# A change to a kernel

A Trainium2 kernel in raw Bass. Each change is traced through the code before it is run; then its result is given, and at the end why.

## The inputs

From the reference program:

~~~python
D_MODEL = 1024
BATCH = 1
SEQ = 2048
DEPTH = 1
DEC_BATCH = 8
DEC_SEQ = 8
PAST_LEN = 8192
PAGE_SIZE = 128
HEAD_DIM = 64
H_A = 8
Q_LORA = 384
KV_LORA = 256
QK_NOPE = 64
QK_ROPE = 32
V_HEAD = 64
H_B = 4
DILATED_PATTERNS = ((128, 1), (512, 4), (2048, 16))
WIN_MAX = 2048
ROT_DIM = HEAD_DIM // 4
H_C = 4
N_MEM = 256
MIX_A = H_A * V_HEAD
MIX_B = H_B * HEAD_DIM
MIX_C = H_C * HEAD_DIM
MIX_WIDTH = MIX_A + MIX_B + MIX_C
ROPE_THETA = 500000.0
EPS = 1e-6
Q_BLOCK = 128
ATT_SCALE = HEAD_DIM ** -0.5
MLA_SCALE = (QK_NOPE + QK_ROPE) ** -0.5
PROJ_SIZES = (Q_LORA, KV_LORA, QK_ROPE, MIX_B, MIX_B, MIX_B, MIX_C, MIX_WIDTH)
D_PROJ = sum(PROJ_SIZES)
SPLIT_POINTS = tuple(int(c) for c in np.cumsum(PROJ_SIZES)[:-1])
kernel_name = 'hymba_mla_dilated_memxattn_decode_step'
_drawn_inputs = setup_inputs
def setup_inputs(seed: int = 0) -> dict:
    key = jax.random.key(seed)
    ks = jax.random.split(key, 21)
    n_pages = PAST_LEN // PAGE_SIZE
    n_used = DEC_BATCH * n_pages
    n_pool = n_used + n_used // 4
    buf_len = min(WIN_MAX, PAST_LEN)
    def normal(k, shape, scale=1.0):
        return jax.random.normal(k, shape, jnp.float32) * scale
    def gain(k, n):
        return 1.0 + normal(k, (DEPTH, n), 0.01)
    page_table = jax.random.permutation(ks[5], n_pool)[:n_used].reshape(DEC_BATCH, n_pages).astype(jnp.int32)
    return {
        'x_prompt': normal(ks[0], (BATCH, SEQ, D_MODEL)),
        'x_sample': normal(ks[1], (DEC_BATCH, DEC_SEQ, D_MODEL)),
        'mem_prompt': normal(ks[2], (BATCH, N_MEM, D_MODEL)),
        'cache_ckv': normal(ks[3], (DEPTH, n_pool, PAGE_SIZE, KV_LORA)),
        'cache_krope': normal(ks[4], (DEPTH, n_pool, PAGE_SIZE, QK_ROPE)),
        'page_table': page_table,
        'cache_win_k': normal(ks[6], (DEPTH, DEC_BATCH, buf_len, H_B, HEAD_DIM)),
        'cache_win_v': normal(ks[7], (DEPTH, DEC_BATCH, buf_len, H_B, HEAD_DIM)),
        'cache_mem_k': normal(ks[8], (DEPTH, DEC_BATCH, N_MEM, H_C, HEAD_DIM)),
        'cache_mem_v': normal(ks[9], (DEPTH, DEC_BATCH, N_MEM, H_C, HEAD_DIM)),
        'norm_in': gain(ks[10], D_MODEL),
        'w_in': normal(ks[11], (DEPTH, D_MODEL, D_PROJ), D_MODEL ** -0.5),
        'q_a_norm': gain(ks[12], Q_LORA),
        'w_uq': normal(ks[13], (DEPTH, Q_LORA, H_A, QK_NOPE + QK_ROPE), Q_LORA ** -0.5),
        'kv_a_norm': gain(ks[14], KV_LORA),
        'w_uk': normal(ks[15], (DEPTH, KV_LORA, H_A, QK_NOPE), KV_LORA ** -0.5),
        'w_uv': normal(ks[16], (DEPTH, KV_LORA, H_A, V_HEAD), KV_LORA ** -0.5),
        'mem_norm': gain(ks[17], D_MODEL),
        'w_mem_kv': normal(ks[18], (DEPTH, D_MODEL, 2 * MIX_C), D_MODEL ** -0.5),
        'w_out': normal(ks[19], (DEPTH, MIX_WIDTH, D_MODEL), MIX_WIDTH ** -0.5),
        'norm_final': 1.0 + normal(ks[20], (D_MODEL,), 0.01),
    }
def setup_inputs(seed=0):
    import zlib
    import numpy as np
    out = dict(_drawn_inputs(seed))
    spreads = {}
    factors = {'cache_ckv': 7.248,
     'cache_krope': 8.0,
     'norm_in': 5.728,
     'q_a_norm': 8.0,
     'kv_a_norm': 5.792,
     'mem_norm': 5.769,
     'norm_final': 5.872}
    for name, (base, spread) in spreads.items():
        noise = np.random.default_rng([zlib.crc32(name.encode()), seed]).standard_normal(out[name].shape)
        drawn = base * np.exp(spread * noise) if base else spread * noise
        out[name] = jnp.asarray(drawn.astype(out[name].dtype))
    for name, factor in factors.items():
        out[name] = (out[name] * factor).astype(out[name].dtype)
    return out
~~~

## The kernel

This version passes the check below. Parts that the changes do not touch are left out, as marked.

~~~python
# ... lines 1 to 4 stand in the diff
F32 = mybir.dt.float32
F32R = mybir.dt.float32r
I32 = mybir.dt.int32
ALU = mybir.AluOpType
ACT = mybir.ActivationFunctionType
AXX = mybir.AxisListType.X
P = 128
D = 1024
DK = D // P
SEQ = 2048
NT_PROMPT = SEQ // P
DEC_B, DEC_T = 8, 8
# ... lines 17 to 19 left out
H_A, NOPE, ROPE, VH = 8, 64, 32, 64
QL, KVL = 384, 256
H_B, H_C, HD = 4, 4, 64
ROT = HD // 4
NMEM = 256
MIX_A = H_A * VH
# ... lines 26 to 29 left out
MLA_SCALE = (NOPE + ROPE) ** -0.5
NEG = -1e30
LOWEST = -3e38
CHUNKS = [(0, QL + ROPE), (QL + ROPE, KVL + 256), (QL + ROPE + KVL + 256, 512), (QL + ROPE + KVL + 256 + 512, 256)]
W_COLS = sum(n for _, n in CHUNKS)
NC = len(CHUNKS)
FB_CQ, FB_CKV, FB_QC, FB_KR, FB_QB, FB_KB, FB_N = 0, 3, 5, 7, 8, 10, 12
class Buffers:
# ... lines 38 to 40 left out
    def sb(self, name, shape, dt=F32):
        return self.stack.enter_context(self.nc.sbuf_tensor(f"{self.prefix}_{name}", shape, dt, side=self.side))
    def ps(self, name, shape):
        return self.stack.enter_context(self.nc.psum_tensor(f"{self.prefix}_{name}", shape, F32))
    def sem(self, name):
        self.sems.append(self.nc.alloc_semaphore(f"{self.prefix}_{name}"))
# ... lines 47 to 56 left out
def input_projection(nc, io, in_rms, mkT, mv):
    RAW = 3
    with ExitStack() as stack:
# ... lines 60 to 66 left out
        ident = b.sb("ident", [P, P])
# ... lines 68 to 70 left out
        rows = b.sb("rows", [P, 2, D])
# ... lines 72 to 112 left out
        def _(sp):
# ... lines 114 to 135 left out
            sp.dma_start(ident[:], io["ident"]).then_inc(consts, 16)
# ... lines 137 to 140 left out
            def store(n, u):
                sp.wait_ge(rope_done, n + 3)
                sp.wait_ge(act_evac, NC * n + 2 * NC)
                t = bass.ds(n * P, P)
                sp.dma_start(io["ckv_out"][t, :], ckv[:, u, :]).then_inc(stored, 16)
                sp.dma_start(io["kr_out"][t, :], kr[:, u, :]).then_inc(stored, 16)
                sp.dma_start(io["wk_out"][t, :].rearrange("t (h d) -> t h d", d=HD), qkb[:, u, H_B:, :]).then_inc(stored, 16)
                sp.dma_start(io["wv_out"][t, :], vb[:, u, :]).then_inc(stored, 16)
                sp.wait_ge(stored, n * 64 + 64)
                sp.sem_inc(staging_free, 1)
# ... lines 151 to 157 left out
            with sp.Fori(1, NT_PROMPT // 2) as i:
                for u in range(2):
                    load(i * 2 + u, i, u)
                    store(i * 2 + u - 2, u)
# ... lines 162 to 169 left out
        def _(pool):
            def store(n, u):
                t = bass.ds(n * P, P)
                dst = io["featT"].rearrange("(f p) t -> p f t", p=P)
                for g in range(3):
                    pool.wait_ge(tr_evac, n * 3 + g + 3)
                    if g == 1:
                        pool.dma_start(dst[:, 4:7, t], featT[:, g, 0:3, :]).then_inc(featT_stored, 16)
                        pool.dma_start(io["featT"][FB_KR * P:FB_KR * P + ROPE, t], featT[0:ROPE, g, 3, :]).then_inc(featT_stored, 16)
                    else:
                        pool.dma_start(dst[:, 4 * g:4 * g + 4, t], featT[:, g, :, :]).then_inc(featT_stored, 16)
                pool.wait_ge(featT_stored, n * 64 + 64)
                pool.sem_inc(featT_free, 3)
# ... lines 183 to 244 left out
        def _(dve):
# ... lines 246 to 252 left out
            def tile(n, u, last=False):
# ... lines 254 to 263 left out
                dve.tensor_scalar(v[:, u, 1:3], v[:, u, 1:3], EPS, None, ALU.add).then_inc(v_done, 1)
# ... lines 265 to 289 left out
                dve.tensor_tensor(y2, bt[:, 2, :, :], bt[:, 3, :, :], ALU.add).then_inc(rope_done, 1)
# ... lines 291 to 314 left out
            dve.tensor_scalar(mem_v[:], mem_ss[:], 1.0 / D, EPS, ALU.mult, ALU.add).then_inc(mem_mean, 1)
# ... lines 316 to 321 left out
        def _(pe):
# ... lines 323 to 334 left out
            def transposes(n, u):
# ... lines 336 to 338 left out
                groups = [[cq[:, u, 0:P], cq[:, u, P:2 * P], cq[:, u, 2 * P:], ckv[:, u, 0:P]],
# ... lines 340 to 385 left out
class Host:
    CH, CW = 512, 256
# ... lines 388 to 391 left out
        self.ident = self.buf[:, self.RAW:]
# ... lines 393 to 397 left out
class LatentWeights:
    CH = 512
# ... lines 400 to 415 left out
def prompt_windows_and_memory(nc, io, mkT, mv, ahead):
    REC = 256 + 2 * H_B
    NBUF, PART = 4, SEQ // 4
    with ExitStack() as stack:
# ... lines 420 to 425 left out
        ident = b.sb("ident", [P, P])
# ... lines 427 to 429 left out
        probs = b.sb("probs", [P, 2, H_B, 2 * P])
# ... lines 431 to 442 left out
        scores = b.ps("scores", [P, 2, 2, H_B // 2, 2 * P])
        turned = b.ps("turned", [P, 2, H_B, 2, HD])
        outs = b.ps("outs", [P, 4, P])
        back = b.ps("back", [P, 512])
# ... lines 447 to 465 left out
        def run(eng, slot, drain, drain_first=False, unrolled=()):
# ... lines 467 to 470 left out
            for s, seg in enumerate(SEGS):
# ... lines 472 to 478 left out
                if seg in unrolled:
                    for w in range(NBUF, NT_PROMPT):
                        slot(w, w // NBUF, w % NBUF, s, seg, list(range(drain + 1)), False)
                    continue
                with eng.Fori(1, NT_PROMPT // NBUF) as i:
                    for q in range(NBUF):
                        slot(i * NBUF + q, i, q, s, seg, list(range(drain + 1)), False)
            for q in range(drain):
                behind(len(SEGS) - 1, q)
        def strided(buf, seg, w, i, q, back, n):
            if seg == "d16":
                return buf[:, :, :].rearrange("p h (m r) -> p h r m", r=16)[:, :, bass.ds(w, 1), :].rearrange("p h o m -> p h (o m)")
            if seg == "d4":
                lo = (q - back) * P
# ... lines 493 to 501 left out
        def _(sp):
            blocks = lambda f: io["featT"].rearrange("(f p) t -> p f t", p=P)[:, f:f + 2, 0:SEQ]
            sp.dma_start(xT[:, :, 0:NBUF * P], blocks(FB_QC)[:, :, 0:NBUF * P]).then_inc(x_first, 16)
            sp.dma_start(ident[:], io["ident"]).then_inc(consts, 16)
# ... lines 506 to 521 left out
            def slot(w, i, q, s, seg, stages, first):
                if 0 in stages and seg != "mem":
# ... lines 524 to 526 left out
                    for j in range(n):
                        at = 2 - n + j
# ... lines 529 to 534 left out
                        sp.dma_start(v_tile[:, q, at, :], rows).then_inc(v_loaded[q], 32 // n)
# ... lines 536 to 563 left out
        def _(pool):
            pool.memset(zeros[:], 0.0).then_inc(zeroed, 1)
            def add_patterns(v, qv, s):
# ... lines 567 to 573 left out
                pool.tensor_tensor(added[:, u, :], weighted[:, u, 1, :], weighted[:, u, 2, :], ALU.add).then_inc(pair_added, 1)
# ... lines 575 to 577 left out
            def split_ahead(step):
# ... lines 579 to 596 left out
                elif step < 6 + 2 * ahead.QK:
                    k, low = divmod(step - 6, 2)
                    for gs, ns in ahead.QPARTS:
# ... lines 600 to 604 left out
                        else:
                            pool.wait_ge(ahead.wq_loaded, 16 * H_A)
# ... lines 607 to 614 left out
            def stage(w, i, q, s, seg, first):
# ... lines 616 to 619 left out
                src = xT if seg == "mem" else qT
# ... lines 621 to 624 left out
                pool.tensor_copy(q_tile[:, u, :, :], strided(src, seg, w, i, q, 0, P)).then_inc(staged, 2 if seg == "mem" else 1)
# ... lines 626 to 711 left out
        def _(dve):
# ... lines 713 to 716 left out
            def slot(w, i, q, s, seg, stages, first):
                base = s * NT_PROMPT
                if 0 in stages:
# ... lines 720 to 728 left out
                    add = zeros if seg == "mem" else mask
# ... lines 730 to 756 left out
                if 2 in stages:
# ... lines 758 to 762 left out
                    if seg in ("d16", "d4"):
                        dve.tensor_copy(rec[:, qv, 0, 0:256], back[:, 0:256]).then_inc(result_done, 1)
                    elif seg == "d1":
# ... lines 766 to 768 left out
                        dve.tensor_tensor(out[:, qv, :], added[:, u, :], weighted[:, u, 0, :], ALU.add).then_inc(result_done, 1)
# ... lines 770 to 777 left out
        rows = H_A * DEC_T
# ... lines 779 to 784 left out
class PromptState:
    CH = 512
# ... lines 787 to 793 left out
def prompt_latent_projections(nc, io, prompt, sample, ahead, host):
    CH = 512
    NCK = SEQ // CH
    OUTS_V, OUTS_K, OUTS_Q = 4, 4, 6
    PER = OUTS_V + OUTS_K + OUTS_Q
    Q_ORDER = (0, 4, 1, 5, 2, 3)
    SWAP_HALVES = list(range(ROPE // 2, ROPE)) + list(range(ROPE // 2))
    BANKS = 7
# ... lines 802 to 804 left out
    Q = H_A * DEC_T
    by_head = lambda ap: ap.rearrange("p s (h t) -> p h s t", t=DEC_T)
    QK, KK = QL // P, KVL // P
    with ExitStack() as stack:
# ... lines 809 to 830 left out
        ident = b.sb("ident", [P, P])
# ... lines 832 to 867 left out
        def _(sp):
# ... lines 869 to 880 left out
            for c in range(NCK):
# ... lines 882 to 884 left out
                if c == 0:
# ... lines 886 to 891 left out
                    sp.dma_start(ident[:], io["ident"]).then_inc(new_loaded, 16)
# ... lines 893 to 1012 left out
        def _(act):
# ... lines 1014 to 1022 left out
            def side_step(what, k):
                if what == "query":
                    act.wait_ge(queried, 1)
                    act.activation(nope[:].rearrange("p h t -> p (h t)"), side[0:NOPE, :], ACT.Copy).then_inc(nope_kept, 1)
                elif what == "latent":
                    act.wait_ge(latent_done, k + 1)
                    act.activation(by_head(q_lat[:, k, :, :]), by_sample, ACT.Copy).then_inc(latent_kept, 1)
                elif what == "score":
                    act.wait_ge(new_link, 3)
                    act.activation(p_new[:], p_new[:], ACT.Exp, scale=MLA_SCALE).then_inc(new_exp, 1)
                elif what == "value":
# ... lines 1034 to 1036 left out
            for c in range(NCK):
                for i in range(PER):
# ... lines 1039 to 1047 left out
                    src = acc[:, (c * PER + i) % BANKS, :]
                    if i < OUTS_V:
                        act.activation(val[:, c * 4 + i, :, :].rearrange("p h n -> p (h n)"), src, ACT.Copy).then_inc(act_kept, 1)
                    elif i < OUTS_V + OUTS_K:
                        if c:
                            act.wait_ge(k_stored, 16 * c)
                        act.activation(k_nope[:, i - OUTS_V, :], src, ACT.Copy).then_inc(act_kept, 1)
                    else:
                        if c:
                            act.wait_ge(qn_stored, 16 * c)
                        act.activation(q_nope[:, Q_ORDER[i - OUTS_V - OUTS_K], :], src, ACT.Copy).then_inc(act_kept, 1)
# ... lines 1059 to 1061 left out
        def _(dve):
# ... lines 1063 to 1071 left out
            def side_step(what, k):
                if what == "query":
# ... lines 1074 to 1076 left out
                    heads = lambda rows: rotT[rows, :].rearrange("p (o t) -> p o t", o=1).broadcast_to([32, H_A, NS])
# ... lines 1078 to 1080 left out
                    for r in range(4):
                        dve.tensor_tensor(by_head(q_rot[32 * r:32 * r + 32, r, :, :]), rot_a[64:96, :, :].rearrange("p h (s t) -> p h s t", t=DEC_T),
                                          rot_b[64:96, :, :].rearrange("p h (s t) -> p h s t", t=DEC_T), ALU.add).then_inc(q_rotated, 1)
                elif what == "score":
                    dve.wait_ge(new_scored, 1)
                    by_new = lambda ap: ap.rearrange("q (s o) -> q s o", o=1).broadcast_to([Q, DEC_B, DEC_T])
                    link(dve.tensor_tensor(p_new[:], side[0:Q, 0:NS].rearrange("q (s t) -> q s t", t=DEC_T),
                                           new_mask[:].rearrange("q (o t) -> q o t", o=1).broadcast_to([Q, DEC_B, DEC_T]), ALU.add), new_link, 1)
                    link(dve.tensor_reduce(top_new[:], p_new[:], AXX, ALU.max), new_link, 2)
                    dve.tensor_scalar(nb[0:Q, :, 0:1].rearrange("q s o -> q (s o)"), top_new[:], -MLA_SCALE, None, ALU.mult)
                    dve.tensor_tensor(p_new[:], p_new[:], by_new(top_new[:]), ALU.subtract).then_inc(new_link, 1)
                elif what == "turn":
                    dve.wait_ge(new_exp, 1)
                    dve.tensor_reduce(total[0:Q, :], p_new[:], AXX, ALU.add).then_inc(new_summed, 1)
# ... lines 1095 to 1098 left out
            for c in range(NCK):
                if c == NCK - 1:
# ... lines 1101 to 1103 left out
                    dve.tensor_scalar(sample.rows_of[:], pages[:].rearrange("p (g j) -> p g j", j=PG)[:, :, 0], float(PAGE // M_ROWS), lane16[:, 0:1], ALU.mult, ALU.add)
                cols = slice(c * CH, (c + 1) * CH)
                for i in range(PER):
# ... lines 1107 to 1115 left out
                    src = acc[:, (c * PER + i) % BANKS, :]
                    if i < OUTS_V:
                        dve.tensor_copy(val[:, c * 4 + i, :, :].rearrange("p h n -> p (h n)"), src).then_inc(dve_kept, 1)
                    elif i < OUTS_V + OUTS_K:
                        if c:
                            dve.wait_ge(k_stored, 16 * c)
                        dve.tensor_copy(k_nope[:, i - OUTS_V, :], src).then_inc(dve_kept, 1)
                    else:
# ... lines 1124 to 1128 left out
                        dve.stream_shuffle(swapped[:], src, SWAP_HALVES).then_inc(halves_swapped, 1)
                        dve.tensor_tensor(turned_cos[:], src, cos[:, cols], ALU.mult).then_inc(dve_kept, 1)
# ... lines 1131 to 1136 left out
                        dve.tensor_tensor(q_rope[:, u, :], turned_cos[:], turned_sin[:], ALU.add).then_inc(roped, 1)
                    if (c, i) in SIDE:
                        side_step(*SIDE[c, i])
def prompt_latent_attention(nc, io, prompt, sample, host):
    QB = 2
    CW = QB * P
    CH = 512
    NI = SEQ // CW
    UNITS = [(m, i) for m in range(H_A // 2) for i in (range(NI) if m % 2 == 0 else reversed(range(NI)))]
    NU = len(UNITS)
    def key_blocks(i, j):
        return QB * i + j + 1
    def width(u, j, c):
        return min(CH, key_blocks(UNITS[u][1], j) * P - c * CH)
    def chunks(i, j):
        return -(-key_blocks(i, j) * P // CH)
    STEPS_OF_SCORES = [(u, j, c) for u, (m, i) in enumerate(UNITS) for j in range(QB) for c in range(chunks(i, j))]
    SCORES = [(u, j, c, s) for u, j, c in STEPS_OF_SCORES for s in range(2)]
    PAIRS = [i + 1 for m, i in UNITS]
    first_of = {}
    for k, (u, j, c) in enumerate(STEPS_OF_SCORES):
        first_of.setdefault(u, k)
    unit_end = [first_of.get(u + 1, len(STEPS_OF_SCORES)) for u in range(NU)]
# ... lines 1160 to 1206 stand in the diff
    pair_at = {(u, p): sum(PAIRS[:u]) + p for u in range(NU) for p in range(PAIRS[u])}
    def turns_until(r):
        return sum(what == "turn" for what, u, p in ring[:r])
    def last_turn(u):
        return ring_at["turn", u, PAIRS[u] - 1]
    with ExitStack() as stack:
        b = Buffers(nc, stack, "mla")
        qn_raw, qr_raw, k_raw = host.qn_raw, host.qr_raw, host.k_raw
# ... lines 1215 to 1221 stand in the diff
        out = b.sb("out", [P, 2, QB, 2, VH])
        mask = b.sb("mask", [P, CH])
        zero = b.sb("zero", [P, 1])
        ident = host.ident
        NR = NU * QB * 2
        lowest = b.sb("lowest", [P, NR, SEQ // CH])
# ... lines 1228 to 1230 left out
        scores = b.ps("scores", [P, 3, CH])
# ... lines 1232 to 1237 left out
            b.sem(n) for n in ("first_q_high", "first_q_ready", "first_k_high", "first_k_ready"))
        scores_done, masked, biased, exp_done = (b.sem(n) for n in ("scores_done", "masked", "biased", "exp_done"))
        ring_done, turned_act, turned_dve, pv_done, out_kept, inverted = (
            b.sem(n) for n in ("ring_done", "turned_act", "turned_dve", "pv_done", "out_kept", "inverted"))
        stored = [b.sem(f"stored{i}") for i in range(2)]
        masks = b.sem("masks")
# ... lines 1244 to 1249 stand in the diff
                m, i = UNITS[u]
                cols = slice(i * CW, (i + 1) * CW)
                if u == 2:
                    sp.wait_ge(first_q_ready, 2)
                elif u > 2:
                    sp.wait_ge(q_ready, 2 * (u - 2))
                if u == 6:
                    sp.wait_ge(prompt.qn_stored, 16 * SEQ // CH)
                    sp.wait_ge(prompt.qr_last_stored, 64)
                sp.dma_start(qn_raw[:, u % 2, :], io["mla_qn"][m * P:(m + 1) * P, cols]).then_inc(q_loaded[u % 2], 16)
                sp.dma_start(qr_raw[:, u % 2, :], io["mla_qr"][m * P:(m + 1) * P, cols]).then_inc(q_loaded[u % 2], 16)
# ... lines 1261 to 1265 left out
            def load_k(m):
                if m == 1:
                    sp.wait_ge(first_k_ready, 4)
                else:
                    sp.wait_ge(k_ready, 4 * (m - 1))
                sp.dma_start(k_raw[:], io["mla_k"][m * P:(m + 1) * P, :]).then_inc(k_loaded, 16)
            def store(u):
                m, i = UNITS[u]
                sp.wait_ge(turned_dve, ring_at["back", u, 0] + 1)
                rows = io["mix"][i * CW:(i + 1) * CW, m * P:(m + 1) * P].rearrange("(j p) d -> p j d", p=P)
                sp.dma_start(rows, out[:, u % 2, :, :, :].rearrange("p j s d -> p j (s d)")).then_inc(stored[u % 2], 16)
            AFTER = 4
            sp.dma_start(mask[:], io["mla_mask"]).then_inc(masks, 16)
            sp.dma_start(ident, io["ident"]).then_inc(consts, 16)
            load_q(1)
            for c in range(1, SEQ // CH):
                load_first_k(c)
            for u in range(2, NU):
                load_q(u)
                if u % NI == 5 and u // NI + 1 < H_A // 2:
                    load_k(u // NI + 1)
                if u >= AFTER:
                    store(u - AFTER)
            for u in range(NU - AFTER, NU):
                store(u)
            for s in range(2):
                sp.wait_ge(stored[s], 16 * (NU // 2))
        @block.gpsimd
        def _(pool):
            pool.memset(zero[:], 0.0).then_inc(padded, 1)
            def split_q(u):
                pool.wait_ge(q_loaded[u % 2], 32 * (u // 2 + u % 2))
                if u >= 2:
                    pool.wait_ge(scores_done, 2 * unit_end[u - 2])
# ... lines 1300 to 1305 left out
            def split_k(m, c):
                pool.wait_ge(k_loaded, 16 * m)
                if m >= 2:
                    pool.wait_ge(scores_done, 2 * unit_end[NI * (m - 1) - 1])
# ... lines 1310 to 1314 left out
            for u in range(1, NU):
                split_q(u)
                if u % NI in (5, 6) and u // NI + 1 < H_A // 2:
                    for c in (0, 1) if u % NI == 5 else (2, 3):
                        split_k(u // NI + 1, c)
# ... lines 1320 to 1322 left out
            pool.wait_ge(k_ready, 4 * (H_A // 2 - 1))
            pool.indirect_dma_start(host.page, None, ckv_rows, rows).then_inc(host.page_loaded, 16)
            pool.wait_ge(q_ready, 2 * (NU - 1))
            pool.indirect_dma_start(host.page_kr, None, kr_rows, rows).then_inc(host.page_kr_loaded, 16)
        @block.tensor
        def _(pe):
            def score(k):
                u, j, c = STEPS_OF_SCORES[k]
                m, i = UNITS[u]
# ... lines 1332 to 1338 left out
                elif u % NI == 0:
# ... lines 1340 to 1345 left out
                for a, (lhs, rhs) in enumerate(parts):
                    for s in range(2):
                        at = 2 * k + s
                        if a == 0 and at >= 3:
                            pe.wait_ge(masked, at - 2)
                        rows = slice(64 * s, 64 * s + 64)
                        mm = pe.matmul(scores[:, at % 3, 0:n], lhs[rows, :], rhs[rows, :], start=a == 0, stop=a == len(parts) - 1)
# ... lines 1353 to 1358 left out
            def turn(u, p):
                i = UNITS[u][1]
                r = ring_at["turn", u, p]
                if r == 0:
                    pe.wait_ge(consts, 16)
                pe.wait_ge(exp_done, 2 * QB * (u + 1))
                slot_free(r)
                for kb in range(2):
                    at = 2 * p + kb
                    for w in range(2 * QB):
                        s, j = divmod(w, QB)
                        src = at
                        if at >= key_blocks(i, j):
                            if u:
                                continue
                            src = 0
# ... lines 1375 to 1381 stand in the diff
                g, r = pair_at[u, p], ring_at["turn", u, p]
                pe.wait_ge(turned_act, turns_until(r + 1))
                pe.wait_ge(turned_dve, r + 1)
                if p == 0 and u:
                    pe.wait_ge(out_kept, u)
                for kb in range(2):
                    at = 2 * p + kb
                    q0 = max(0, at - QB * i) * P
                    for s in range(2):
                        mm = pe.matmul(outs[64 * s:64 * s + 64, q0:CW], val[:, at, 2 * m + s, :],
                                       turned_into[g % RING][:, kb, s * CW + q0:(s + 1) * CW], start=at == 0, stop=at == 2 * PAIRS[u] - 1)
                mm.then_inc(pv_done, 1)
            def back(u):
                r = ring_at["back", u, 0]
                pe.wait_ge(out_kept, u + 1)
                slot_free(r)
                for j in range(QB):
                    mm = pe.transpose(turned[:, r % 2, 0, j * P:(j + 1) * P], outT[:, u % 2, j * P:(j + 1) * P], ident)
                mm.then_inc(ring_done, 1)
            for what, a, p in STEPS:
                if what == "score":
                    score(a)
                elif what == "turn":
                    turn(a, p)
                elif what == "value":
                    value(a, p)
                else:
                    back(a)
        def kept_lanes(u, p, lane):
            g, r = pair_at[u, p], ring_at["turn", u, p]
# ... lines 1412 to 1414 left out
        def _(act):
            def cast_first_k(c):
                cols = slice(c * CH, (c + 1) * CH)
                act.wait_ge(first_k_loaded[c], 16 if c else 48)
                act.activation(k_hi[:, 0, cols], k_raw[:, cols], ACT.Copy).then_inc(first_k_high, 1)
            def exponentials(u, j, s):
                at, w = (u * QB + j) * 2 + s, s * QB + j
                if (u, j) in row_of_chunks:
# ... lines 1423 to 1429 stand in the diff
                act.wait_ge(ring_done, r + 1)
                if g == 0:
                    act.wait_ge(prompt.qn_stored, 16 * SEQ // CH)
                if g == 2:
                    act.wait_ge(prompt.k_stored, 16 * SEQ // CH)
                if g >= RING:
                    act.wait_ge(pv_done, g - RING + 1)
                dst, src = kept_lanes(u, p, 0)
                act.activation(dst, src, ACT.Copy).then_inc(turned_act, 1)
            def keep_out(u):
                act.wait_ge(pv_done, pair_at[u, PAIRS[u] - 1] + 1)
                if u >= 2:
                    act.wait_ge(ring_done, ring_at["back", u - 2, 0] + 1)
                act.activation(outT[:, u % 2, :], outs[:, 0:CW], ACT.Copy).then_inc(out_kept, 1)
            act.wait_ge(host.first_loaded, 48)
# ... lines 1445 to 1463 stand in the diff
        def _(dve):
            def split_first_k(c):
                cols = slice(c * CH, (c + 1) * CH)
                dve.wait_ge(first_k_high, c + 1)
                dve.tensor_tensor(k_lo[:, 0, cols], k_raw[:, cols], k_hi[:, 0, cols].bitcast(F32), ALU.subtract).then_inc(first_k_ready, 1)
            def keep_scores(n):
# ... lines 1470 to 1482 stand in the diff
                    dve.tensor_reduce(bias[:, at - 1:at + 1], lowest[:, at - 1:at + 1, 0:c + 1], AXX, ALU.min).then_inc(biased, 1)
            def keep_turned(u, p):
                g, r = pair_at[u, p], ring_at["turn", u, p]
                dve.wait_ge(ring_done, r + 1)
                if g == 0:
# ... lines 1488 to 1492 left out
                dst, src = kept_lanes(u, p, 1)
                dve.tensor_copy(dst, src).then_inc(turned_dve, 1)
            def finish(u):
                r, rows = ring_at["back", u, 0], slice(2 * QB * u, 2 * QB * (u + 1))
                dve.wait_ge(exp_done, 2 * QB * (u + 1))
                dve.reciprocal(inv[:, rows], total[:, rows]).then_inc(inverted, 1)
                dve.wait_ge(inverted, u + 1)
                dve.wait_ge(ring_done, r + 1)
                if u >= 2:
                    dve.wait_ge(stored[u % 2], 16 * (u // 2))
                dve.tensor_tensor(out[:, u % 2, :, :, :].rearrange("p j s d -> p (j s) d"),
                                  turned[:, r % 2, 0, 0:QB * P].rearrange("p (w d) -> p w d", d=VH),
                                  inv[:, rows].rearrange("p (w o) -> p w o", o=1).broadcast_to([P, 2 * QB, VH]), ALU.mult).then_inc(turned_dve, 1)
            dve.wait_ge(padded, 1)
            for n, (hi, lo, raw) in enumerate(((qn_hi, qn_lo, qn_raw), (qr_hi, qr_lo, qr_raw))):
# ... lines 1508 to 1510 left out
                dve.tensor_tensor(lo[:, 0, :], raw[:, 0, :], hi[:, 0, :].bitcast(F32), ALU.subtract).then_inc(first_q_ready, 1)
            dve.wait_ge(masks, 16)
            for what, a, p in STEPS:
                if what == "score":
                    u, j, c = STEPS_OF_SCORES[a]
# ... lines 1516 to 1519 left out
                elif what == "turn":
                    keep_turned(a, p)
                elif what == "back":
# ... lines 1523 to 1533 left out
        self.junk, self.y, self.rows = spare[:, D:], self.raw[0], self.pairs[1]
# ... lines 1535 to 1540 left out
def sample_attention(nc, io, sample, late, host):
# ... lines 1542 to 1544 left out
    Q = H_A * DEC_T
    W = H_B * DEC_T
    AHEAD = late.PAGES_AHEAD
    SPARSE, WIN_TILES, REST_TILES = 6, 8, 2
    REST = REST_TILES * P + DEC_T
    WAYS = WIN_TILES * P // 2 + REST
    ITEMS = []
    LAST = DEC_B - 1
    for s in range(DEC_B):
        if s == LAST:
            ITEMS.extend([("win", s, 0), ("rest", s, 1)])
        for g in range(NG):
            ITEMS.append(("past", s, g))
            if s < LAST and g == (5 if s == 0 else 2):
                ITEMS.append(("win", s, 0))
            if s < LAST and g == (NG - 1 if s == 0 else 5):
                ITEMS.append(("rest", s, 1))
    N = len(ITEMS)
    item_of = {item: n for n, item in enumerate(ITEMS)}
# ... lines 1564 to 1570 left out
    HALF = M // 2
    PG = GK // PAGE
    new = slice(SEQ, SEQ + NS)
    with ExitStack() as stack:
        b = Buffers(nc, stack, "dec")
        rows_of = sample.rows_of
        ident = host.ident
        ident2 = b.sb("ident2", [P, Q])
        w_v = b.sb("w_v", [P, H_A * 2, VH])
# ... lines 1580 to 1583 left out
        probs = b.sb("probs", [P, 2, HALF, P])
# ... lines 1585 to 1594 left out
        latT = b.sb("latT", [P, 2, H_A, NS])
# ... lines 1596 to 1610 left out
        scores = b.ps("scores", [P, 2, 512])
# ... lines 1612 to 1634 left out
        PAST_LINKS, WIN_LINKS = 9, 13
        K_LOADS, V_LOADS = (DEC_T + 2) * 16, (DEC_T + 3) * 16
        @block.sync
        def _(sp):
# ... lines 1639 to 1670 left out
            for h in range(2):
                sp.dma_start(ident2[h * Q:(h + 1) * Q, :], io["ident"][h * Q:(h + 1) * Q, h * Q:(h + 1) * Q]).then_inc(consts, 16)
                sp.dma_start(swap[h * Q:(h + 1) * Q, :], io["ident"][(1 - h) * Q:(2 - h) * Q, :]).then_inc(consts, 16)
# ... lines 1674 to 1732 left out
        def _(pe):
# ... lines 1734 to 1751 left out
            def score(n):
# ... lines 1753 to 1812 left out
            def value(n):
# ... lines 1814 to 1825 left out
                values = v_rows[:, s % 2, :, :] if kind == "win" else slots[past_of(n) % AHEAD]
# ... lines 1827 to 1858 left out
        def _(act):
# ... lines 1860 to 1869 left out
            def exponentials(n):
                kind, s, g = ITEMS[n]
                u = n % 2
                act.wait_ge(biased, n + 1)
                if kind != "past":
                    row = probs[:, u, :, :].rearrange("p j k -> p (j k)")[:, 0:REST if kind == "rest" else 512]
                    act.activation(row, row, ACT.Exp, bias=nb_win[:, g, s:s + 1], scale=ATT_SCALE, accum_out=total_win[:, g, s:s + 1]).then_inc(exp_done, 1)
                    return
                l = past_of(n)
                act.activation(shrink[:, l:l + 1], nb[:, s, g:g + 1], ACT.Exp, bias=nb[:, s, g + 1:g + 2], scale=-1.0)
                if n >= 2:
                    act.wait_ge(p_done, n - 1)
                act.activation(probs[:, u, :, :].rearrange("p j k -> p (j k)"), scores[:, u, :], ACT.Exp, bias=nb[:, s, g + 1:g + 2],
                               scale=MLA_SCALE, accum_out=part[:, l:l + 1]).then_inc(exp_done, 1)
# ... lines 1884 to 1910 left out
        def _(dve):
# ... lines 1912 to 1927 left out
            def maxima(n):
# ... lines 1929 to 1931 left out
                if kind != "past":
                    if n >= 2:
                        dve.wait_ge(p_done, n - 1)
                    lo, hi = (0, 512) if kind == "win" else (512, WAYS)
# ... lines 1936 to 1941 left out
                dve.tensor_scalar(nb[:, s, g + 1:g + 2], gmax[:, u:u + 1], -MLA_SCALE, nb[:, s, g:g + 1], ALU.mult, ALU.min).then_inc(biased, 1)
# ... lines 1943 to 1947 left out
            def accumulate(n):
# ... lines 1949 to 1958 left out
                dve.scalar_tensor_tensor(acc[:, s, :], acc[:, s, :], shrink[:, l:l + 1], outs[:, 0:KVL], ALU.mult, ALU.add).then_inc(acc_done, 1)
            def window_queries():
# ... lines 1961 to 1971 left out
                dve.scalar_tensor_tensor(ways_mask[:], ways[:], 1.0 / ATT_SCALE, ways_mask[:], ALU.mult, ALU.add).then_inc(ways_link, 1)
                dve.wait_ge(ways_link, 2)
            def keep_latent(c, some, j):
                cols = slice(some[0] * DEC_T, (some[-1] + 1) * DEC_T)
                src = extra[:, c * P + j * Q:c * P + (j + len(some)) * Q].rearrange("p (s h t) -> p s h t", h=H_A, t=DEC_T)
# ... lines 1977 to 1983 left out
            def past_falls(some, across, k):
# ... lines 1985 to 1987 left out
                at = k * PAST_LINKS
                link(dve.tensor_tensor(low[:, some], across[:, 0, some], nb[:, some, NG], ALU.min), fin_link, at + 1)
                dve.tensor_tensor(fall[:, 0, some], nb[:, some, NG], low[:, some], ALU.subtract).then_inc(fin_link, 1)
                dve.tensor_tensor(fall[:, 1, some], across[:, 0, some], low[:, some], ALU.subtract).then_inc(fin_link, 1)
            def past_shares(some, across, k):
                at = k * PAST_LINKS
# ... lines 1994 to 2020 left out
            def combine(s):
# ... lines 2022 to 2025 left out
                dve.scalar_tensor_tensor(mine, acc_win[0:W, 1, s, 0:KVL], w_win[:, 2, s:s + 1], mine, ALU.mult, ALU.add).then_inc(win_dve, 1)
# ... lines 2027 to 2065 left out
def output_projection(nc, io, in_rms, late):
    with ExitStack() as stack:
# ... lines 2068 to 2072 left out
        ident = b.sb("ident", [P, P])
        x_raw, junk, out, rows = late.x, late.junk, late.y, late.rows
# ... lines 2075 to 2097 left out
        def _(sp):
            sp.dma_start(ident[:], io["ident"]).then_inc(consts, 16)
# ... lines 2100 to 2188 left out
        def _(dve):
# ... lines 2190 to 2212 left out
            def slot(n, k, u, front=True, ahead=True, back=True, split=True, last=False):
# ... lines 2214 to 2225 left out
                if back:
                    w = 1 - u
                    dve.wait_ge(rows_loaded[w], k * 16 + 16 * u)
                    for c in range(2):
                        dve.wait_ge(y_done, n * 2 + c + 2)
                        part = rows[:, w, c * 512:(c + 1) * 512]
                        dve.tensor_tensor(part, part, y[:, c, :], ALU.add).then_inc(summed, 1)
                    dve.wait_ge(squared, n)
                    dve.tensor_scalar(v[:, w:w + 1], ss[:, w:w + 1], 1.0 / D, EPS, ALU.mult, ALU.add).then_inc(meansq, 1)
# ... lines 2235 to 2241 left out
        def _(pe):
# ... lines 2243 to 2253 left out
            def turn(n):
# ... lines 2255 to 2323 left out
def window_multiplicity():
    rows = [16 * (16 * g + p % 16) + p // 16 for g in range(6) for p in range(P)] + list(range(1536, WIN + DEC_T))
    mult = np.zeros((DEC_T, len(rows)), np.float32)
    at = {r: j for j, r in enumerate(rows)}
# ... lines 2328 to 2399 left out
~~~

## The check

Each version is built for the chip and then run in the instruction-level simulator with its race detector on. The run must end, and the outputs must be finite and agree with the reference within bounds. A version can fail by a data race, a semaphore race, a deadlock, NaN or inf, wrong values, a read of memory that it has not written, or a refusal by the build. The simulator fills memory that was never written with NaN and refuses most reads of bytes that still belong to an earlier tile.

## Change 1, to the kernel above

~~~diff
--- before.py
+++ after.py
@@ -1,4 +1,5 @@
 from contextlib import ExitStack
+import math
 import numpy as np
 import concourse.bass as bass
 from concourse import mybir
@@ -1160,47 +1161,64 @@
     score_at = {entry: n for n, entry in enumerate(SCORES)}
     rows_of_chunks = [(u, j) for u, (m, i) in enumerate(UNITS) for j in range(QB) if chunks(i, j) > 1]
     row_of_chunks = {row: n for n, row in enumerate(rows_of_chunks)}
-    def groups(u):
-        return -(-PAIRS[u] // 2)
-    GROUPS = [(u, list(range(2 * g, min(2 * g + 2, PAIRS[u])))) for u in range(NU) for g in range(groups(u))]
-    slots_of = [sum(2 * groups(v) for v in range(u)) for u in range(NU + 1)]
-    SCORED_AHEAD = 2
-    def scored_by(t):
-        for u in range(NU):
-            end = slots_of[u] - SCORED_AHEAD
-            if t < end:
-                begin = slots_of[u - 1] - SCORED_AHEAD
-                return unit_end[u] - (unit_end[u] - first_of[u]) * (end - t) // (end - begin)
-        return len(STEPS_OF_SCORES)
+    ALL_PAIRS = [(u, p) for u in range(NU) for p in range(PAIRS[u])]
+    GROUPS = [ALL_PAIRS[n:n + 2] for n in range(0, len(ALL_PAIRS), 2)]
+    group_of = {pair: n for n, both in enumerate(GROUPS) for pair in both}
+    ROWS, RING_COLS = 2 * QB, 4 * QB * SEQ
+    row_width = [key_blocks(i, QB - 1) * P for m, i in UNITS]
+    row_base, freed_by, held, at = [], [], {}, 0
+    for u in range(NU):
+        size = ROWS * row_width[u]
+        if at + size > RING_COLS:
+            at = 0
+        over = [v for v, (lo, hi) in held.items() if lo < at + size and at < hi]
+        row_base.append(at)
+        freed_by.append(max(over) if over else None)
+        held = {v: span for v, span in held.items() if v not in over}
+        held[u] = (at, at + size)
+        at += size
+    RATE, LEAD = 2.3, 2.0
+    def scored_by(n):
+        ends = [unit_end[u] - RATE * max(0, group_of[u, 0] - LEAD - n) for u in range(NU)]
+        return max(0, math.ceil(max(ends)))
+    PLACES = ("ttbvv", "ttsbvv", "ttsbvvs", "ttsbvsvs", "tstsbvsvs")
+    ACROSS = ("ttbvv", "ttbvsv", "ttsbvsv", "ttsbvsvs", "tstsbvsvs")
     def order():
-        k = 0
+        k, backs, turned_to = 0, [], -1
         def scores_until(end):
             nonlocal k
-            while k < end:
+            while k < min(end, len(STEPS_OF_SCORES)):
+                u, j, c = STEPS_OF_SCORES[k]
+                if freed_by[u] is not None and freed_by[u] > turned_to:
+                    return
                 yield ("score", k, 0)
                 k += 1
-        def values_of(group):
-            u, both = group
-            for a in both:
-                yield ("value", u, a)
-        yield from scores_until(scored_by(0))
-        back = None
-        for n, (u, both) in enumerate(GROUPS):
-            for a in both:
-                yield ("turn", u, a)
-            yield from scores_until(scored_by(2 * n + 1))
-            if back is not None:
-                yield ("back", back, 0)
-                back = None
-            if n:
-                yield from values_of(GROUPS[n - 1])
-                if GROUPS[n - 1][0] != u:
-                    back = GROUPS[n - 1][0]
-            yield from scores_until(scored_by(2 * n + 2))
-        if back is not None:
-            yield ("back", back, 0)
-        yield from values_of(GROUPS[-1])
-        yield ("back", NU - 1, 0)
+        yield from scores_until(scored_by(-1))
+        for n in range(len(GROUPS) + 1):
+            turns = list(GROUPS[n]) if n < len(GROUPS) else []
+            values = list(GROUPS[n - 1]) if n else []
+            end = max(k, scored_by(n))
+            across = len(values) == 2 and values[0][0] != values[1][0]
+            for what in (ACROSS if across else PLACES)[min(end - k, 4)]:
+                if what == "t" and turns:
+                    u, p = turns.pop(0)
+                    yield from scores_until(unit_end[u])
+                    assert k >= unit_end[u]
+                    yield ("turn", u, p)
+                    if p == PAIRS[u] - 1:
+                        turned_to = u
+                elif what == "s":
+                    yield from scores_until(min(k + 1, end))
+                elif what == "b":
+                    yield from (("back", u, 0) for u in backs)
+                    backs = []
+                elif what == "v" and values:
+                    u, p = values.pop(0)
+                    yield ("value", u, p)
+                    if p == PAIRS[u] - 1:
+                        backs.append(u)
+            yield from scores_until(end)
+        yield from (("back", u, 0) for u in backs)
     STEPS = list(order())
     ring = [(what, u, p) for what, u, p in STEPS if what in ("turn", "back")]
     ring_at = {s: r for r, s in enumerate(ring)}
@@ -1215,7 +1233,7 @@
         qn_hi, qn_lo, qr_hi, qr_lo = (b.sb(n, [P, 2, CW], F32R) for n in ("qn_hi", "qn_lo", "qr_hi", "qr_lo"))
         k_hi, k_lo = (b.sb(n, [P, 2, SEQ], F32R) for n in ("k_hi", "k_lo"))
         val, kr_parts = prompt.val, prompt.kr_parts
-        probs = b.sb("probs", [P, 2, 2 * QB, SEQ])
+        probs = b.sb("probs", [P, RING_COLS])
         turned_into = [half[:].rearrange("p (a b) t -> p a b t", a=2)[:, a, :, :] for half in (prompt.q_nope, prompt.k_nope) for a in range(2)]
         RING = len(turned_into)
         outT = b.sb("outT", [P, 2, CW])
@@ -1244,6 +1262,9 @@
         first_k_loaded = [host.first_loaded] + [b.sem(f"first_k_loaded{c}") for c in range(1, 4)]
         block = stack.enter_context(nc.Block())
         CHUNK_BEHIND = {1: 1, 2: 2, 4: 3}
+        def row_of(u, w, lo, n):
+            first = row_base[u] + w * row_width[u] + lo
+            return probs[:, first:first + n]
         @block.sync
         def _(sp):
             def load_q(u):
@@ -1375,7 +1396,7 @@
                         for lane in range(2):
                             rows = slice(64 * lane, 64 * lane + 64)
                             mm = pe.transpose(turned[:, r % 2, lane, (kb * 2 * QB + w) * 64:(kb * 2 * QB + w + 1) * 64],
-                                              probs[rows, u % 2, w, src * P:(src + 1) * P], ident[rows, rows])
+                                              row_of(u, w, src * P, P)[rows, :], ident[rows, rows])
                 mm.then_inc(ring_done, 1)
             def value(u, p):
                 m, i = UNITS[u]
@@ -1423,7 +1444,7 @@
                     act.wait_ge(biased, row_of_chunks[u, j] + 1)
                 else:
                     act.wait_ge(masked, score_at[u, j, 0, s] + 1)
-                row = probs[:, u % 2, w, 0:key_blocks(UNITS[u][1], j) * P]
+                row = row_of(u, w, 0, key_blocks(UNITS[u][1], j) * P)
                 act.activation(row, row, ACT.Exp, bias=bias[:, at:at + 1], scale=-1.0, accum_out=total[:, at:at + 1]).then_inc(exp_done, 1)
             def keep_turned(u, p):
                 g, r = pair_at[u, p], ring_at["turn", u, p]
@@ -1445,19 +1466,22 @@
             act.activation(qn_hi[:, 0, :], qn_raw[:, 0, :], ACT.Copy).then_inc(first_q_high, 1)
             cast_first_k(0)
             act.activation(qr_hi[:, 0, :], qr_raw[:, 0, :], ACT.Copy).then_inc(first_q_high, 1)
+            waiting = []
             for what, a, p in STEPS:
                 if what == "score":
                     u, j, c = STEPS_OF_SCORES[a]
                     if j == 0 and c == 0 and u in CHUNK_BEHIND:
                         cast_first_k(CHUNK_BEHIND[u])
-                    for s in range(2):
-                        if c == 0 and (u or j):
-                            exponentials(*((u, j - 1, s) if j else (u - 1, QB - 1, s)))
-                    if a == len(STEPS_OF_SCORES) - 1:
-                        for s in range(2):
-                            exponentials(u, j, s)
+                    if waiting:
+                        exponentials(*waiting.pop(0))
+                    if c == chunks(UNITS[u][1], j) - 1:
+                        waiting.extend([(u, j, 0), (u, j, 1)])
                 elif what == "turn":
+                    while waiting and waiting[0][0] <= a:
+                        exponentials(*waiting.pop(0))
                     keep_turned(a, p)
+                    if waiting:
+                        exponentials(*waiting.pop(0))
                 elif what == "value" and p == PAIRS[a] - 1:
                     keep_out(a)
         @block.vector
@@ -1470,13 +1494,13 @@
                 u, j, c, s = SCORES[n]
                 i = UNITS[u][1]
                 at, w, wide = (u * QB + j) * 2 + s, s * QB + j, width(u, j, c)
-                if j == 0 and c == 0 and s == 0 and u >= 2:
-                    dve.wait_ge(ring_done, last_turn(u - 2) + 1)
+                if j == 0 and c == 0 and s == 0 and freed_by[u] is not None:
+                    dve.wait_ge(ring_done, last_turn(freed_by[u]) + 1)
                 dve.wait_ge(scores_done, n + 1)
                 last = c == chunks(i, j) - 1
                 add = mask[:, CH - wide:] if last else zero[:].broadcast_to([P, CH])
                 low = bias[:, at:at + 1] if chunks(i, j) == 1 else lowest[:, at, c:c + 1]
-                dve.tensor_tensor_reduce(probs[:, u % 2, w, c * CH:c * CH + wide], scores[:, n % 3, 0:wide], add, -MLA_SCALE, -LOWEST,
+                dve.tensor_tensor_reduce(row_of(u, w, c * CH, wide), scores[:, n % 3, 0:wide], add, -MLA_SCALE, -LOWEST,
                                          ALU.add, ALU.min, low).then_inc(masked, 1)
                 if last and c and s:
                     dve.wait_ge(masked, n + 1)
~~~

### Trace

1. Hunks in order.
 - `import math` is added for `math.ceil`.
 - The schedule is rewritten: GROUPS now pair the flat list ALL_PAIRS across units. `row_base`, `freed_by` and `held` place each unit's probability rows in a ring of RING_COLS columns. `scored_by`, PLACES and ACROSS decide where scores, turns, backs and values fall.
 - `probs` changes shape to [P, RING_COLS].
 - `row_of` is added. The PE transpose in `turn` and the ACT exponential read through it.
 - ACT uses a `waiting` list for its exponentials.
 - DVE `keep_scores` waits on `last_turn(freed_by[u])` and writes through `row_of`.
 - The SP, Pool, store and load code is not altered.

2. Space. The old `probs` had 2·4·2048 = 16384 floats per partition. RING_COLS = 4·2·2048 = 16384, so there is no growth.

3. Ring placement. A unit of query block i takes 4·256·(i+1) = 1024(i+1) columns.
 - u0 to u4 take 0-1024, 1024-3072, 3072-6144, 6144-10240 and 10240-15360.
 - u5 (6144) wraps to 0-6144, freed_by 2. u6 takes 6144-13312, freed_by 4. u7 (8192) wraps to 0-8192, freed_by 6.
 - u8 takes 8192-16384. `held` now contains only u7, so freed_by[8] is None although u6 lay at 6144-13312.

 Does u8 overwrite u6 unguarded? DVE executes u7's first `keep_scores` earlier, and that waits for `last_turn(6)`. The semaphore value has been reached before DVE goes on to u8. That closes it, and dropping an overlapped unit from `held` is covered in the same way elsewhere.

4. Row extents. `row_of(u, w, c*CH, wide)` stays within row_width, since key_blocks(i, 1)·128 = 256(i+1). Transposes for j = 0 at the block past its width take `continue` when u > 0. For u = 0 they use src 0, which is written. The turn at r = 0 and turn (1,0) at r = 1 fill both slots of `turned`, so later skipped columns hold finite data.

5. ACT list. Rows enter `waiting` in row order, and each turn of unit a first drains entries with unit ≤ a. PE's `exp_done` wait of 2·QB·(u+1) therefore counts exactly the exponentials of units 0 to u. At the last unit's turn all remaining rows are drained. Each exponential waits on `masked` or `biased` from scores already placed earlier in STEPS. No fault here.

6. Unit order against the loads. SP runs `load_q(u)`, then `store(u - AFTER)` with AFTER = 4, for u from 2. So `load_q(v)` is issued only after `store(v-5)` has passed `sp.wait_ge(turned_dve, ring_at["back", u, 0] + 1)`. DVE increments `turned_dve` once per ring entry, so that value needs `finish(v-5)`, which waits for PE's `back(v-5)`. Does STEPS place back(v-5) before the first score of v, for every v?

7. Numbers needed. Score steps per unit are 2,2,4,4,6,6,8,8 for i = 0 to 7, which is 40 per m. For m = 1, i runs downwards: u8 40-47, u9 48-55, u10 56-61, u11 62-67, u12 68-71, u13 72-75, u14 76-77, u15 78-79; u16 begins at 80.
 - Pairs: u9 44-50, u10 51-56, u11 57-61, u12 62-65, u15 71, u22 93-99. u22 starts in group 46 and unit_end[22] = 112.

8. First trips. u5's first score is step 18, and it needs back(0). scored_by(1) = ceil(32 − 2.3·7) = 16 and scored_by(2) = ceil(18.2) = 19. Iteration 2 adds three scores, and its values (1,0) and (1,1) are pairs 1 and 2 of one unit, so PLACES[3] = "ttsbvsvs" applies. That gives score 16, back(0), then 17 and 18. back(0) is in time, because value(0,0), in group 0, was placed in iteration 1.

9. A middle trip. scored_by(n) takes the maximum over all units, and u22 pulls scores forward over the small units.
 - scored_by(28) = ceil(112 − 2.3·16 = 75.2) = 76.
 - scored_by(29) = ceil(112 − 2.3·15 = 77.5) = 78. The nearest rivals are u21 at 104 − 2.3·12 = 76.4 and u23 at 120 − 2.3·19 = 76.3.
 - scored_by(30) = ceil(79.8) = 80.

 So iteration 30 starts at k = 78 and places 78 and 79, both of u15.

10. Is step 78 held back by freed_by? u9 to u12 go to 0-7168, 7168-13312, 0-5120 and 5120-9216. u13, u14 and u15 go to 9216-12288, 12288-14336 and 14336-15360 with freed_by None. Nothing holds step 78.

11. Where is back(10)? Its last pair, 56, is in group 28 = (56, 57), whose values are placed in iteration 29. The 'v' letters come after 'b' in every string, so back(10) waits for the 'b' of iteration 30. That iteration's values are group 29 = (58, 59), both of u11, and end − k = 2, so PLACES[2] = "ttsbvvs" applies. The first 's' is score 78, the first score of u15, and it stands before 'b'.

12. Follow it on the engines.
 - PE at score 78 needs unit 15's queries. The exact PE wait is in left-out lines, but the split queries come from Pool's `split_q(15)`, which waits on `q_loaded[1]`.
 - That needs SP's `load_q(15)`. At u = 14 SP issues `load_q(14)` and then blocks in `store(10)` on `turned_dve`.
 - That count needs DVE's `finish(10)`, which waits on `ring_done` from PE's `back(10)`.
 - PE's `back(10)` stands behind score 78 in PE's own program.

 The cycle is PE → Pool → SP → DVE → PE, with no other incrementer in it.

13. The next unit shows the same. scored_by(31) = ceil(82.1) = 83 puts score 80 of u16 in iteration 31, while back(11) (last pair 61, group 30) comes in iteration 32.

14. Weighing. The ring reuse and the exponential order close. The static step order lets unit 15's scores precede back(10), while SP's unchanged AFTER = 4 puts store(10) ahead of load_q(15). This does not depend on timing, and earlier units meet no fault in the printed lines. The forecast is a kernel that stops with PE waiting for queries that are never loaded.

Verdict before the run: it deadlocks (chance of passing: 4 in 100).

### Result

The version deadlocked.

~~~text
DeadlockException: Deadlock detected!
simulate(): machine quiescent with 12 timeline(s) still parked — deadlock:
  Core 0: PL waits for SP, SP waits for DVE, DVE waits for PE, PE waits for PL.
  The program has branches, so an instruction said to be still to come may never run.
  Core 0: PL is stuck at I-6102 (EventSemaphore, just before kernel.py:1321): mla_q_loaded1 (Sem106) is 224 and must be >= 256. SP I-5854 (DMACopy, kernel.py:1280) would add 16, but comes 1 instruction after I-5852, where SP is stuck; 17 more instructions would add to it.
  Core 0: SP is stuck at I-5852 (DMACopy, kernel.py:1297): mla_turned_dve (Sem126) is 72 and must be >= 73. DVE I-13365 (TensorTensor, kernel.py:1527) would add 1, but comes 6 instructions after I-13357, where DVE is stuck; 103 more instructions would add to it.
  Core 0: DVE is stuck at I-133
~~~

## Trying a fix

Steps 11 and 12: `split_q(15)` needs `mla_q_loaded1` at 32·(7+1)=256; `store(10)` needs `mla_turned_dve` at 73, after 62 turns and ten backs. With `STEPS` in this order, a repair must let `load_q(v)` run far enough ahead: 5 still fails at unit 17, 6 at unit 20.

~~~diff
--- before.py
+++ after.py
@@ -1296,5 +1296,5 @@
                 rows = io["mix"][i * CW:(i + 1) * CW, m * P:(m + 1) * P].rearrange("(j p) d -> p j d", p=P)
                 sp.dma_start(rows, out[:, u % 2, :, :, :].rearrange("p j s d -> p j (s d)")).then_inc(stored[u % 2], 16)
-            AFTER = 4
+            AFTER = 7
             sp.dma_start(mask[:], io["mla_mask"]).then_inc(masks, 16)
             sp.dma_start(ident, io["ident"]).then_inc(consts, 16)
~~~

`load_q(v)` now follows only `store(v - 8)`. Unit 17's first score falls in iteration 31 after `back(9)` in 27, unit 20's in 36 after `back(12)` in 34. Conversely, `finish(w)` now needs `load_q(w + 5)`, hence `split_q(w + 3)` and unit w+1's scores; these precede its first turn and so `back(w)`. No buffer grows, and `stored` still guards `out`. Left-out lines or a race hidden by the deadlock remain the risk. Chance of passing: 85 in 100.

The patched version passed the check.

The patch cures the fault: the run ended and its outputs agreed, though the patched version was not run on a chip. It keeps all of change 1. `store(u)` now stands behind `load_q(u + 7)` instead of `load_q(u + 4)`. The failures forecast for lags 5 and 6 follow from the printed schedule and were not run. `AFTER` remains a literal that `RATE`, `LEAD` or PLACES could outgrow.

## Why change 1 failed

Each of the four engines in the cycle meets its waits in program order, so a wait is never met when its increment can come only after that wait itself has passed. Here PE's score 78, the first of unit 15, stands before `back(10)`, while SP's `load_q(15)` stands behind `store(10)`, which needs `back(10)`. The old schedule spread a unit's scores over the slots of the unit before it, shifted two slots earlier, so unit v's first score came after back(v-5), which kept `AFTER = 4` safe. A chip would hang too: the Trainium skill's page on debugging hangs lists unsatisfiable semaphore waits as a cause.

The trace in hindsight. The forecast was right, and steps 11 and 12 decided it.

Step 8 is false in "values (1,0) and (1,1) are pairs 1 and 2 of one unit". Iteration 2 takes GROUPS[1], pairs 2 and 3, which are (1,1) and (2,0), so ACROSS[3] applies. It is the same string, `"ttsbvsvs"`, and score 18 still follows back(0).

Step 12 rested on left-out lines for PE's own wait; the message's "PE waits for PL" settles it. Step 13's second case, unit 16 against back(11), was never reached in the failing run; in the patched version `load_q(16)` follows only `store(8)`, so it lacks that fault.

To carry over. When a change reorders a static step list (here `STEPS`, which PE, ACT and DVE share), recheck every unchanged queue that runs at a fixed lag (here `AFTER = 4`): for each unit, the step that frees its load must come before the step that needs it.
